# A change to a kernel

A Trainium2 kernel in raw Bass. Each change is traced through the code before it is run; then its result is given, and at the end why.

## The inputs

From the reference program:

~~~python
D_MODEL = 2048
BATCH = 1
SEQ = 1024
DEPTH = 1
DEC_BATCH = 1
DEC_SEQ = 32
PAST_LEN = 512
CHUNK = 64
HEAD_DIM = 64
MIX_WIDTH = D_MODEL
N_HEADS_TOTAL = MIX_WIDTH // HEAD_DIM
H_A = 3 * N_HEADS_TOTAL // 8
H_B = 3 * N_HEADS_TOTAL // 8
H_B_KV = H_B // 3
H_C = N_HEADS_TOTAL - H_A - H_B
W_A = H_A * HEAD_DIM
W_B = H_B * HEAD_DIM
KV_B = H_B_KV * HEAD_DIM
W_C = H_C * HEAD_DIM
SB_BLOCK = 128
WINDOW = 128
B_PREV_CHUNKS = WINDOW // CHUNK
C_PREV_CHUNKS = 8
C_REACH = C_PREV_CHUNKS * CHUNK
REL_CLIP = 128
NORM_EPS = 1e-6
MASK_VALUE = -1e30
SPLIT_SIZES = (W_A, W_A, W_A, W_A, W_B, KV_B, KV_B, W_B, W_C, W_C, W_C, W_C)
D_IN = sum(SPLIT_SIZES)
kernel_name = 'hybrid_streaming_sb_swa_chunkband_step'
_drawn_inputs = setup_inputs
def setup_inputs(seed: int = 0) -> dict:
    key = jax.random.key(seed)
    ks = jax.random.split(key, 14)
    lb, lc = min(WINDOW, PAST_LEN), min(C_REACH, PAST_LEN)
    f32 = jnp.float32
    return {
        'x_prompt': jax.random.normal(ks[0], (BATCH, SEQ, D_MODEL), f32),
        'x_sample': jax.random.normal(ks[1], (DEC_BATCH, DEC_SEQ, D_MODEL), f32),
        'cache_a_k': jax.random.normal(ks[2], (DEPTH, DEC_BATCH, PAST_LEN, H_A, HEAD_DIM), f32),
        'cache_a_v': jax.random.normal(ks[3], (DEPTH, DEC_BATCH, PAST_LEN, H_A, HEAD_DIM), f32),
        'cache_b_k': jax.random.normal(ks[4], (DEPTH, DEC_BATCH, lb, H_B_KV, HEAD_DIM), f32),
        'cache_b_v': jax.random.normal(ks[5], (DEPTH, DEC_BATCH, lb, H_B_KV, HEAD_DIM), f32),
        'cache_c_k': jax.random.normal(ks[6], (DEPTH, DEC_BATCH, lc, H_C, HEAD_DIM), f32),
        'cache_c_v': jax.random.normal(ks[7], (DEPTH, DEC_BATCH, lc, H_C, HEAD_DIM), f32),
        'norm_pre': 1.0 + 0.1 * jax.random.normal(ks[8], (DEPTH, D_MODEL), f32),
        'norm_post': 1.0 + 0.1 * jax.random.normal(ks[9], (DEPTH, D_MODEL), f32),
        'w_in': jax.random.normal(ks[10], (DEPTH, D_MODEL, D_IN), f32) * D_MODEL ** -0.5,
        'w_out': jax.random.normal(ks[11], (DEPTH, MIX_WIDTH, D_MODEL), f32) * MIX_WIDTH ** -0.5,
        'attn_sinks': 0.5 * jax.random.normal(ks[12], (DEPTH, H_B), f32),
        'rel_bias': 0.1 * jax.random.normal(ks[13], (DEPTH, H_C, 2 * REL_CLIP + 1), f32),
    }
def setup_inputs(seed=0):
    import zlib
    import numpy as np
    out = dict(_drawn_inputs(seed))
    spreads = {}
    factors = {'attn_sinks': 6.947, 'rel_bias': 7.318}
    for name, (base, spread) in spreads.items():
        noise = np.random.default_rng([zlib.crc32(name.encode()), seed]).standard_normal(out[name].shape)
        drawn = base * np.exp(spread * noise) if base else spread * noise
        out[name] = jnp.asarray(drawn.astype(out[name].dtype))
    for name, factor in factors.items():
        out[name] = (out[name] * factor).astype(out[name].dtype)
    return out
~~~

## The kernel

This version passes the check below. Parts that the changes do not touch are left out, as marked.

~~~python
from contextlib import ExitStack
import concourse.bass as bass
import numpy as np
from concourse import mybir
F32, F32R, BF16 = mybir.dt.float32, mybir.dt.float32r, mybir.dt.bfloat16
ALU, ACT, AX = mybir.AluOpType, mybir.ActivationFunctionType, mybir.AxisListType
P = 128
D = 2048
KT = D // P
SEQ, DEC, PAST = 1024, 32, 512
TOK = SEQ + DEC
GROUPS = 3
# ... lines 13 to 29 left out
PIECE = 512
RING = 4
# ... lines 32 to 143 left out
def act_plan():
# ... lines 145 to 158 left out
    for pos in range(4):
        plan += [(out_piece_at(pos) + 3.4, "out_hi", 0, pos), (mixed_at(LOAD_OF[KORD[pos]]) + 2.6 + 0.6 * pos, "mixed_hi", 0, pos)]
# ... lines 161 to 170 left out
def dve_plan():
# ... lines 172 to 177 left out
            if kind == "a":
                plan += [(s + 1.2, "cap", u, i), (s + 2.3, "stick", u, i)]
            else:
                plan += [(s + 0.35 * pace(u, i), "biased", u, i), (s + pace(u, i), "normed", u, i)]
        if kind != "a":
            plan.append((START[u][0] + 0.1, "bias", u, 0))
        plan += [(gate_at(u) - 0.1 + 1.2 * n, "gate", u, n) for n in range(3)]
        if kind != "b":
            plan += [(group_end_at(u, k) + 0.6, "mix", u, k) for k in range(3)]
        else:
            plan.append((max(unit_end_at(u), gate_at(u) + 2.3) + 0.9, "mix", u, 0))
    for pos in range(4):
        plan += [(out_piece_at(pos) + 4.2, "out_lo", 0, pos), (mixed_at(LOAD_OF[KORD[pos]]) + 3.4 + 0.6 * pos, "mixed_lo", 0, pos)]
    return sorted(plan, key=lambda e: e[0])
def sp_plan():
    plan = [(piece_at(T, q), "piece", T, q) for T in range(1, TILES) for q in range(4)]
    for u in range(NU):
        if NEW_KV[u]:
            plan += [(TURNS["keys", u] + 1.6, "store_keys", u, 0), (TURNS["values", u] + 1.6, "store_values", u, 0),
                     (TURNS["rows", u] + 1.4, "store_rows", u, 0),
                     (SLOT[u] + 3.0, "cache_keys", u, 0), (SLOT[u] + 4.0, "cache_values", u, 0)]
        if UNITS[u][0] != "a":
            plan.append((bias_at(u), "bias", u, 0))
        plan.append((max(unit_end_at(u), gate_at(u) + 2.3) + 1.6, "store_mixed", u, 0))
    plan += [(out_piece_at(pos), "out_piece", 0, pos) for pos in range(4)]
    plan += [(mixed_at(n), "load_mixed", 0, n) for n in range(len(MIXED_LOADS))]
    return sorted(plan, key=lambda e: e[0])
KORD = [0, 1, 2, 3, 4, 5, 6, 7, 8, 12, 13, 14, 15, 9, 10, 11]
MIXED_LOADS = ((0, 1), (1, 4), (4, 8), (8, 9), (12, 16), (9, 10), (10, 12))
# ... lines 207 to 213 stand in the diff
TILES_BEFORE = [sum(len(TOKSETS[g]) for g, _ in CHUNKS[:c]) for c in range(len(CHUNKS) + 1)]
def build(nc, x_prompt, x_sample, cache_a_k, cache_a_v, cache_b_k, cache_b_v, cache_c_k, cache_c_v,
          norm_pre, norm_post, w_in, w_out, attn_sinks, rel_bias, alibi,
          y_prompt, y_sample, ak_p, av_p, ak_s, av_s, bk_p, bv_p, bk_s, bv_s, ck_p, cv_p, ck_s, cv_s):
    ctx = ExitStack()
    with ctx:
        ORIGIN, FLOATS = 16512, 53060
        ctx.enter_context(nc.sbuf_tensor("whole", [P, FLOATS], F32))
        at = [0]
        def place(name, shape, dt, floats, offset=None):
            if offset is None:
                offset = at[0]
                at[0] += floats
                assert at[0] <= FLOATS, at[0]
            return nc.alloc_sbuf_tensor_at(name, shape, dt, offset=ORIGIN + 4 * offset)
        def sem(name):
            return ctx.enter_context(nc.semaphore(name))
        ACT_N = KT * TOK
        act_hi_t = place("act_hi", [P, ACT_N + P - DEC], F32R, ACT_N + P - DEC)
        act_lo_t = place("act_lo", [P, ACT_N + P - DEC], F32R, ACT_N + P - DEC)
        act_hi = act_hi_t[:, 0:ACT_N].rearrange("p (k t) -> p k t", k=KT)
        act_lo = act_lo_t[:, 0:ACT_N].rearrange("p (k t) -> p k t", k=KT)
        res_hi = place("res_hi", [P, KT, TOK], F32, 0, 0)
        res_lo = place("res_lo", [P, KT, TOK], F32, 0, ACT_N + P - DEC)
        ring0 = at[0]
        w_raw = place("w_raw", [P, RING, PIECE], F32, RING * PIECE)
        w_lo = place("w_lo", [P, RING, PIECE], F32R, 0, ring0)
        w_hi = place("w_hi", [P, RING, PIECE], F32R, RING * PIECE)
        mask_c = place("mask_c", [P, 512], F32, 512)
# ... lines 243 to 283 left out
        def bank(b, n=512, r=P, c=0):
            return ps[0:r, 512 * b + c:512 * b + c + n]
        def z_bank(key):
            return 3 + 2 * SETS[key][0]
        def head_bank(u, i, h):
            return 3 + 2 * h if UNITS[u][0] == "c" else z_bank((u, i)) + h
        def wait_turned(eng, key):
            for side in SETS[key]:
                eng.wait_ge(set_free[side], SET_USE[key, side])
        X = 3
        O_BANK = 7
        mixed_d = nc.dram_tensor("mixed_scratch", (D, TOK), F32, kind="Internal").ap()
        ext_d = nc.dram_tensor("rel_ext", (H_C, 384), F32, kind="Internal")
        toep_d = nc.dram_tensor("rel_toeplitz", (H_C, P, 2 * P), F32, kind="Internal").ap()
        x_in = [sem(f"x_in{i}") for i in range(3)]
        gain_in = sem("gain_in")
        x_sq, x_var, x_std, x_rstd, x_norm = (sem(n) for n in ("x_sq", "x_var", "x_std", "x_rstd", "x_norm"))
        xt_done, x_hi, x_lo = sem("xt_done"), sem("x_hi"), sem("x_lo")
        consts, zeroed = sem("consts"), sem("zeroed")
        rel_in, ext_made, ext_out, toep_out = sem("rel_in"), sem("ext_made"), sem("ext_out"), sem("toep_out")
        raw_in = [sem(f"raw_in{i}") for i in range(RING)]
        hi_made, lo_made, piece_used = sem("hi_made"), sem("lo_made"), sem("piece_used")
        proj_done, proj_out = sem("proj_done"), sem("proj_out")
        kc_in, vc_in = sem("kc_in"), sem("vc_in")
        k_stored, v_stored, cache_moved = sem("k_stored"), sem("v_stored"), sem("cache_moved")
        z_ready = sem("z_ready")
        set_free = [sem("set_free0"), sem("set_free1")]
        e_ready, e_capped, l_ready, sp_ready, sum_ready, t_ready, w_ready, carry_ready = (
            sem(n) for n in ("e_ready", "e_capped", "l_ready", "sp_ready", "sum_ready", "t_ready", "w_ready", "carry_ready"))
        s_biased, p_exp, den_made, p_normed = (sem(n) for n in ("s_biased", "p_exp", "den_made", "p_normed"))
        wt_done, pv_done = sem("wt_done"), sem("pv_done")
        gate_exp, gate_capped, gate_ln, gate_sum, gate_sig, gate_made, mix_made, mix_stored = sem("gate_exp"), sem("gate_capped"), sem("gate_ln"), sem("gate_sum"), sem("gate_sig"), sem("gate_made"), sem("mix_made"), sem("mix_stored")
        o_kept = sem("o_kept")
# ... lines 317 to 322 stand in the diff
        yv_sum, yv_var, yv_std, yv_rstd = (sem(n) for n in ("yv_sum", "yv_var", "yv_std", "yv_rstd"))
        res_in = [sem("res_in0"), sem("res_in1")]
        late_res_in = [sem(f"late_res_in{i}") for i in range(5)]
        fin_made, y_stored, late_stored = sem("fin_made"), sem("y_stored"), sem("late_stored")
        w_in_v = w_in[0].rearrange("(k p) c -> p k c", p=P)
        w_out_v = w_out[0].rearrange("(k p) c -> p k c", p=P)
        CONSTS = 9
        PARTS_OUT = {"a": ((PAST, SEQ), (0, PAST), (SEQ, TOK)), "c": ((0, PAST), (PAST, SEQ), (SEQ, TOK))}
        PARTS_OUT["b"] = PARTS_OUT["c"]
        def step_no(u, i):
            return STEP0[u] + i + 1
        def band_no(u, i):
            return BAND0[u] + i + 1
        def head_no(u, t):
            return HEAD0[u] + t + 1
        def pv_no(u, n):
            return PV0[u] + n + 1
        def late_res(j):
            return (res_hi, res_lo)[j // 2][:, 8 * (j % 2):8 * (j % 2) + 8, P:3 * P]
        def mix_no(u, k):
# ... lines 343 to 348 stand in the diff
            kind = UNITS[u][0]
            if m < TT:
                n = m + 1 if kind == "a" else min(m + 1, 2 if kind == "b" else 5)
                return [(None, m + 1 - n + c, P) for c in range(n)]
            return [(c, None, P) for c in range(1 if kind == "b" else 4)] + [(None, TT, DEC)]
        def unit_cols(what, u):
            kind, i, r = UNITS[u]
            base = {"a": dict(q=A_Q, k=A_K, v=A_V, g=A_G), "b": dict(q=B_Q, k=B_K, v=B_V, g=B_G),
                    "c": dict(q=C_Q, k=C_K, v=C_V, g=C_G)}[kind][what]
            if kind == "b" and what in "qg":
                h0 = 2 * REP * i + r
                return [base + DH * h0, base + DH * (h0 + REP)]
            return [base + P * i]
        def caches_of(u):
            kind, i, r = UNITS[u]
            return {"a": (cache_a_k, cache_a_v), "b": (cache_b_k, cache_b_v), "c": (cache_c_k, cache_c_v)}[kind]
        def cache_blocks(u):
            return 1 if UNITS[u][0] == "b" else 4
        def units_of(kv):
            return [u for u in range(NU) if KV[u] == kv]
        def half_of(j, half):
            tt = TOKSETS[1][j]
            rows = rows_of(tt)
            o = y[0:rows, j, 1024 * half:1024 * half + 1024]
            if tt < TT:
                return o.rearrange("p (k c) -> p k c", c=256), late_res(j)[:, 4 * half:4 * half + 4, :]
            return o, x_res[half][0:rows, :]
        block = ctx.enter_context(nc.Block())
        @block.sync
        def _(sp):
# ... lines 379 to 456 left out
            def out_piece(c, pos):
                g, n = CHUNKS[c]
                pc = P3 + KT * c + pos
                if pos >= RING:
                    sp.wait_ge(piece_used, 3 * TILES + (KT - 1) * c + pos - 3)
# ... lines 462 to 465 left out
                elif pos < 3:
                    sp.wait_ge(piece_used, 3 * TILES + (KT - 1) * c - 2 + pos)
                else:
                    sp.wait_ge(y_done, TILES_BEFORE[c])
                sp.dma_start(w_raw[:, pc % RING, :], w_out_v[:, KORD[pos], PIECE * n:PIECE * n + PIECE]).then_inc(raw_in[pc % RING], 16)
            def mixed_load(n):
# ... lines 472 to 483 left out
                sp.dma_start(act_lo[:, k0:k1, :].bitcast(F32),
# ... lines 485 to 494 left out
                elif what == "store_rows":
                    wait_turned(sp, ("rows", u))
                    store_sample(u, 0)
                    store_sample(u, 1)
                elif what == "cache_keys":
                    sp.wait_ge(k_stored, 32 * (KV[u] + 1))
                    cache_in(u, 0)
                elif what == "cache_values":
                    if u:
                        sp.wait_ge(pv_done, PV0[u])
                    cache_in(u, 1)
                elif what == "bias":
                    bias_load(u)
                elif what == "store_mixed":
                    store_mixed(u)
                elif what == "out_piece":
                    out_piece(0, n)
                elif what == "load_mixed":
                    mixed_load(n)
            def gain_chunk(c):
                n = CHUNKS[c][1]
                if c >= 2:
                    sp.wait_ge(y_out, TILES_BEFORE[c - 1])
                sp.dma_start(post_gain[c % 2], norm_post[0, PIECE * n:PIECE * n + PIECE].partition_broadcast(P)).then_inc(post_in[c % 2], 16)
            def late_residual(j):
                tt = TOKSETS[1][j]
                if tt < TT:
                    sp.wait_ge(y_done, TILES_BEFORE[NCH])
                    sp.dma_start(late_res(j), x_prompt[0, P * tt:P * tt + P, :].rearrange("p (k c) -> p k c", c=256)).then_inc(late_res_in[j], 16)
# ... lines 524 to 529 stand in the diff
                tt, half = divmod(e, 2)
                c = slice(1024 * half, 1024 * half + 1024)
                if tt < TT:
                    sp.dma_start(x_res[half], x_prompt[0, P * tt:P * tt + P, c]).then_inc(res_in[half], 16)
                else:
# ... lines 535 to 546 stand in the diff
            late_residual(4)
            for j, tt in enumerate(TOKSETS[1]):
                for half in (0, 1):
                    c = slice(1024 * half, 1024 * half + 1024)
                    sp.wait_ge(fin_made, 2 * tt + half + 1)
                    if tt < TT:
                        sp.dma_start(y_prompt[0, P * tt:P * tt + P, c], y[:, j, c]).then_inc(late_stored, 16)
                    else:
                        sp.dma_start(y_sample[0, :, c], y[0:DEC, j, c]).then_inc(late_stored, 16)
        @block.tensor
        def _(pe):
            mm = nc.tensor.matmul
            def x_tile(t):
                rows = rows_of(t)
                for g in range(4):
                    pe.wait_ge(x_norm, t + 1)
                    if t:
                        pe.wait_ge(x_lo, 4 * t + g - 3)
                    for c in range(4):
                        last = nc.tensor.transpose(bank(X + g, rows, P, rows * c),
                                                   x_t[t % 3][0:rows, P * (4 * g + c):P * (4 * g + c) + P],
                                                   ident[0:rows, 0:rows])
                    last.then_inc(xt_done, 1)
            def product(g, q):
                for kk in range(4):
                    k = 4 * q + kk
                    wh, wl = w_hi[:, q, P * kk:P * kk + P], w_lo[:, q, P * kk:P * kk + P]
                    ah, al = act_hi[:, k, GN * g:GN * g + GN], act_lo[:, k, GN * g:GN * g + GN]
                    mm(bank(g, GN), wh, ah, start=(k == 0), stop=False)
                    mm(bank(g, GN), wh, al, start=False, stop=False)
                    last = mm(bank(g, GN), wl, ah, start=False, stop=(k == KT - 1))
# ... lines 578 to 614 left out
            def stick_scores(u, i):
                m, k0, w = A_STEPS[i]
                zb, keys = z_bank((u, i)), kT[KV[u] % 2]
                if m < TT:
                    diagonal = k0 + w == P * (m + 1)
                    if diagonal:
                        for h in range(2):
                            mm(bank(zb + h, P, P, w - P), ident_b[:, :], mask_b[:, :], start=True, stop=False, skip_group_check=True)
                    for h in range(2):
                        hp = slice(DH * h, DH * h + DH)
                        last = mm(bank(zb + h, w), qT[hp, P * m:P * m + P], keys[hp, k0:k0 + w],
                                  start=not diagonal, stop=True, skip_group_check=True)
                else:
                    cached_keys_in(u)
                    mm(bank(zb + 1, DEC, 2 * DEC), ident_b[:, 0:2 * DEC], mask_s[:, :], start=True, stop=False, skip_group_check=True)
                    mm(bank(zb, PAST, 2 * DEC), qbd[:, :], kcT, start=True, stop=True, skip_group_check=True)
                    last = mm(bank(zb + 1, DEC, 2 * DEC), qbd[:, :], keys[:, SEQ:TOK], start=False, stop=True, skip_group_check=True)
                last.then_inc(z_ready, 1)
            def band_scores(u, m):
# ... lines 634 to 643 left out
                for src, k0, w, c in parts:
                    for h in range(2):
                        hp = slice(DH * h, DH * h + DH)
                        last = mm(bank(head_bank(u, m, h), w, rows, c), qT[hp, P * m:P * m + rows], src[hp, k0:k0 + w],
# ... lines 648 to 650 left out
            def stick_turn(u, i):
                m, k0, w = A_STEPS[i]
                zb, s = z_bank((u, i)), stick[(STEP0[u] + i) % 2]
                if m < TT:
                    for h in range(2):
                        for c in range(w // P):
                            last = nc.tensor.transpose(bank(zb + h, P, P, P * c), s[:, w * h + P * c:w * h + P * c + P], ident[:, :])
                else:
                    r = 2 * DEC
                    for c in range(4):
                        nc.tensor.transpose(bank(zb, r, P, r * c), s[0:r, P * c:P * c + P], ident[0:r, 0:r])
                    last = nc.tensor.transpose(bank(zb, r, DEC, r * 4), s[0:r, PAST:PAST + DEC], ident[0:r, 0:r])
                last.then_inc(wt_done, 1)
            def band_turn(u, m):
                rows = rows_of(m)
                for h in range(2):
                    pe.wait_ge(p_normed, head_no(u, 2 * m + h))
                    p = b_s[(STEP0[u] + m) % 2][:, h, :] if UNITS[u][0] == "b" else c_s[h]
                    for n, (_, _, keys) in enumerate(blocks_of(u, m)):
                        last = nc.tensor.transpose(bank(head_bank(u, m, h), rows, keys, rows * n), p[0:rows, P * n:P * n + keys],
# ... lines 671 to 685 left out
            def stick_values(u, i):
# ... lines 687 to 691 left out
                if m < TT:
                    c = P * (m % 4)
                    n = w // P
                    for b in range(n):
                        for h in range(2):
                            hp = slice(DH * h, DH * h + DH)
                            last = mm(ps[hp, 512 * O_BANK + c:512 * O_BANK + c + P], v_nat[KV[u] % 2][:, k0 // P + b, hp],
# ... lines 699 to 701 left out
                else:
                    cached_values_in(u)
                    blks = blocks_of(u, m)
                    for b, blk in enumerate(blks):
                        for h in range(2):
                            hp = slice(DH * h, DH * h + DH)
                            c = 2 * DEC * b + DEC * h
                            last = mm(ps[hp, 512 * O_BANK:512 * O_BANK + DEC], value_rows(u, blk, h), wt[:, c:c + DEC],
                                      start=(b == 0), stop=(b == len(blks) - 1), skip_group_check=True)
                last.then_inc(pv_done, 1)
            def band_values(u, m):
                kind = UNITS[u][0]
                o_free(u, m)
                if m == 0:
                    values_in(u)
                if m == TT:
                    cached_values_in(u)
                rows, blks = rows_of(m), blocks_of(u, m)
                c = P * (m % 4)
                for b, blk in enumerate(blks):
                    for h in range(2):
                        hp = slice(DH * h, DH * h + DH)
                        pt = b_pt[(PV0[u] + m) % 2][:, 256 * h:256 * h + 256] if kind == "b" else c_pt[h]
                        last = mm(ps[hp, 512 * O_BANK + c:512 * O_BANK + c + rows], value_rows(u, blk, h),
                                  pt[:, rows * b:rows * b + rows],
                                  start=(b == 0), stop=(b == len(blks) - 1), skip_group_check=True)
                last.then_inc(pv_done, 1)
            def turn_blocks(zb, src):
                for n in range(8):
                    last = nc.tensor.transpose(bank(zb + n // 4, P, P, P * (n % 4)), src[:, P * n:P * n + P], ident[:, :])
                last.then_inc(z_ready, 1)
            def out_mm(c, pos, j):
                g, n = CHUNKS[c]
                k, s = KORD[pos], TILES_BEFORE[c] + j
                slot = (P3 + KT * c + pos) % RING
                if pos == 0 and s >= 8:
                    pe.wait_ge(y_out, s - 7)
                elif pos == 0 and s < 3:
# ... lines 740 to 748 stand in the diff
                    last.then_inc(piece_used, 1)
            pe.wait_ge(consts, CONSTS)
            for t in range(TT + 1):
                x_tile(t)
                if t in (3, 6):
                    first_project(t // 3 - 1)
            first_project(GROUPS - 1)
            for _, what, u, n in pe_plan():
                if what == "product":
                    project(u, n)
                elif what == "scores":
                    set_ready((u, n))
                    if n == 0:
                        operands_in(u)
                    if UNITS[u][0] == "a":
                        stick_scores(u, n)
                    else:
                        band_scores(u, n)
                elif what == "turn" and UNITS[u][0] == "a":
                    pe.wait_ge(w_ready, step_no(u, n))
                    stick_turn(u, n)
                elif what == "turn":
                    band_turn(u, n)
                elif what == "values":
                    wait_turned(pe, (u, n))
                    if UNITS[u][0] == "a":
                        stick_values(u, n)
                    else:
                        band_values(u, n)
# ... lines 778 to 785 left out
                elif what == "turn_rows":
                    set_ready(("rows", u))
                    pe.wait_ge(proj_out, 3 * TILE_OF["v", u] + 3)
                    zb = z_bank(("rows", u))
                    nc.tensor.transpose(bank(zb, P, DEC), kT[KV[u] % 2][:, SEQ:TOK], ident[:, :])
                    nc.tensor.transpose(bank(zb, P, DEC, P), tmp[:, SEQ:TOK], ident[:, :]).then_inc(z_ready, 1)
                elif what == "turn_cache":
                    set_ready(("cache", u))
                    pe.wait_ge(kc_in, 16 * (KV[u] + 1))
                    zb = z_bank(("cache", u))
                    for b in range(cache_blocks(u)):
                        last = nc.tensor.transpose(bank(zb, P, P, P * b), kc[:, b, :], ident[:, :])
                    last.then_inc(z_ready, 1)
                elif what == "output":
                    pe.wait_ge(mx_lo, n + 1)
                    pe.wait_ge(lo_made, P3 + n + 1)
                    for j in range(3):
                        out_mm(0, n, j)
            pe.wait_ge(o_kept, kept_no(NU - 1, 2))
            wait_turned(pe, (NU - 1, STEPS["b"] - 2))
            wait_turned(pe, (NU - 1, STEPS["b"] - 1))
            for pos in range(LEAD):
                out_mm(0, pos, 3)
            for c, (g, n) in enumerate(CHUNKS):
                tiles = len(TOKSETS[g])
                by_tile = LAST_PIECES if c + 1 == len(CHUNKS) else 0
                for pos in range(0 if c else LEAD, KT - by_tile):
                    if c == 0:
                        pe.wait_ge(mx_lo, pos + 1)
                    pe.wait_ge(lo_made, P3 + KT * c + pos + 1)
                    for j in range(tiles):
# ... lines 817 to 824 stand in the diff
            fn = nc.scalar.activation
            def x_std_of(t):
                rows = rows_of(t)
                act.wait_ge(x_in[t % 3], 16 * (t // 3 + 1))
                fn(squares_x[0:rows, :], x_t[t % 3][0:rows, :], ACT.Square, accum_out=ssq[0:rows, t:t + 1]).then_inc(x_sq, 1)
                act.wait_ge(x_var, t + 1)
                fn(std_x[0:rows, t % 3:t % 3 + 1], var[0:rows, t:t + 1], ACT.Sqrt).then_inc(x_std, 1)
            def x_high(t):
                rows = rows_of(t)
                for g in range(4):
                    act.wait_ge(xt_done, 4 * t + g + 1)
                    fn(act_hi[:, 4 * g:4 * g + 4, P * t:P * t + rows],
                       bank(X + g, 4 * rows).rearrange("p (k t) -> p k t", k=4), ACT.Copy).then_inc(x_hi, 1)
            def high(T, q):
                act.wait_ge(raw_in[q], RAW[T])
                fn(w_hi[:, q, :], w_raw[:, q, :], ACT.Copy).then_inc(hi_made, 1)
            x_std_of(0)
            for t in range(TT + 1):
                if t < TT:
                    x_std_of(t + 1)
                x_high(t)
                if t == 1:
                    for q in range(4):
                        high(0, q)
            act.preload_act_table_set("natural_log_exp_and_others")
            def stick_view(ap, u, i):
                m, k0, w = A_STEPS[i]
                if m < TT:
                    return ap[:, 0:2 * w].rearrange("p (h k) -> p h k", h=2)
# ... lines 854 to 860 left out
            def turned_out(u, i):
# ... lines 862 to 865 left out
                if kind == "a":
# ... lines 867 to 870 left out
                    if m < TT:
                        last = fn(stick_view(wt, u, i), z_view(u, i), ACT.Copy)
                    else:
                        r = 2 * DEC
                        fn(wt[:, 0:4 * r], bank(zb, 4 * r), ACT.Copy)
                        last = fn(wt[0:DEC, 4 * r:5 * r], bank(zb, r, DEC, 4 * r), ACT.Copy)
                elif kind == "c":
                    if PV0[u] + i:
                        act.wait_ge(pv_done, PV0[u] + i)
                    for h in range(2):
                        zh = head_bank(u, i, h)
                        if i < TT:
                            nk = P * len(blocks_of(u, i))
                            last = fn(c_pt[h][:, 0:nk], bank(zh, nk), ACT.Copy)
                        else:
                            fn(c_pt[h][:, 0:4 * DEC], bank(zh, 4 * DEC), ACT.Copy)
                            last = fn(c_pt[h][0:DEC, 4 * DEC:5 * DEC], bank(zh, DEC, DEC, 4 * DEC), ACT.Copy)
                        if h == 0:
                            last.then_inc(set_free[0], 1)
                else:
# ... lines 891 to 894 left out
                    if m < TT:
                        nk = P * len(blocks_of(u, m))
                        last = fn(pt[:, :, 0:nk], z[:, :, 0:nk], ACT.Copy)
                    else:
                        fn(pt[:, :, 0:DEC], z[:, :, 0:DEC], ACT.Copy)
                        last = fn(pt[0:DEC, :, DEC:2 * DEC], z[0:DEC, :, DEC:2 * DEC], ACT.Copy)
                last.then_inc(set_free[SETS[key][-1]], 1)
            def softmax(u, i):
# ... lines 903 to 906 left out
                for h in range(2):
# ... lines 908 to 910 left out
                    fn(s, s, ACT.Exp, bias=neg_max[0:rows, t:t + 1], scale=-1.0,
                       accum_out=row_sum[0:rows, t:t + 1]).then_inc(p_exp, 1)
            def out_high(c, pos):
                pc = P3 + KT * c + pos
                act.wait_ge(raw_in[pc % RING], RAW[TILES - 1] + 16 * (pc // 4 - TILES + 1))
                fn(w_hi[:, pc % RING, :], w_raw[:, pc % RING, :], ACT.Copy).then_inc(hi_made, 1)
            def mixed_hi(pos):
                k = KORD[pos]
                act.wait_ge(mixed_in[LOAD_OF[k]], 16)
                fn(act_hi[:, k, :], act_lo[:, k, :].bitcast(F32), ACT.Copy).then_inc(mx_hi, 1)
            for _, what, u, n in act_plan():
# ... lines 922 to 928 left out
                elif what == "exp":
# ... lines 930 to 932 left out
                    fn(stick_view(stick[(STEP0[u] + n) % 2], u, n), z_view(u, n), ACT.Exp).then_inc(e_ready, 1)
                elif what == "ln":
                    act.wait_ge(e_capped, step_no(u, n))
                    e = stick_view(stick[(STEP0[u] + n) % 2], u, n)
                    fn(e, e, ACT.Ln, bias=1.0).then_inc(l_ready, 1)
                elif what == "weights":
                    act.wait_ge(t_ready, step_no(u, n))
                    e = stick_view(stick[(STEP0[u] + n) % 2], u, n)
                    fn(e, e, ACT.Exp).then_inc(w_ready, 1)
# ... lines 942 to 945 left out
                elif what == "gate":
                    if n == 0:
                        act.wait_ge(proj_out, 3 * TILE_OF["g", u] + 3)
                        fn(tmp, gT, ACT.Exp, scale=-1.0).then_inc(gate_exp, 1)
                    elif n == 1:
                        act.wait_ge(gate_capped, u + 1)
                        fn(tmp, tmp, ACT.Ln, bias=1.0).then_inc(gate_ln, 1)
                    else:
                        act.wait_ge(gate_sum, u + 1)
                        fn(tmp, tmp, ACT.Exp, scale=-1.0).then_inc(gate_sig, 1)
                elif what == "keep":
# ... lines 957 to 960 left out
                    fn(oT[:, a:b], bank(O_BANK, b - a), ACT.Copy).then_inc(o_kept, 1)
                elif what == "keys":
# ... lines 963 to 965 left out
                    fn(k_nat[:, 0:8, :], ps[:, 512 * z_bank(key):512 * z_bank(key) + 1024].rearrange("p (b c) -> p b c", b=8),
                       ACT.Copy).then_inc(set_free[SETS[key][0]], 1)
                elif what == "values":
                    act.wait_ge(z_ready, Z_COUNT[key])
                    if KV[u] >= 2:
                        act.wait_ge(v_stored, 32 * (KV[u] - 1))
                        act.wait_ge(pv_done, PV0[units_of(KV[u] - 2)[-1] + 1])
                    fn(v_nat[KV[u] % 2][:, 0:8, :], ps[:, 512 * z_bank(key):512 * z_bank(key) + 1024].rearrange("p (b c) -> p b c", b=8),
                       ACT.Copy).then_inc(set_free[SETS[key][0]], 1)
                elif what == "rows":
                    act.wait_ge(z_ready, Z_COUNT[key])
                    if KV[u]:
                        act.wait_ge(k_stored, 32 * KV[u])
                    if KV[u] >= 2:
                        act.wait_ge(v_stored, 32 * (KV[u] - 1))
                    fn(k_nat[0:DEC, 8, :], bank(z_bank(key), P, DEC), ACT.Copy)
                    fn(v_nat[KV[u] % 2][0:DEC, 8, :], bank(z_bank(key), P, DEC, P), ACT.Copy).then_inc(set_free[SETS[key][0]], 1)
                elif what == "cache":
                    act.wait_ge(z_ready, Z_COUNT[key])
                    n_keys = P * cache_blocks(u)
                    fn(kcT[:, 0:n_keys], bank(z_bank(key), n_keys), ACT.Copy).then_inc(set_free[SETS[key][0]], 1)
            def std_of(tt):
                rows = rows_of(tt)
                act.wait_ge(yv_var, tt + 1)
                fn(std_y[0:rows, tt:tt + 1], var_y[0:rows, tt:tt + 1], ACT.Sqrt).then_inc(yv_std, 1)
            def squares(c, j):
                g, n = CHUNKS[c]
                s, tt = TILES_BEFORE[c] + j, TOKSETS[g][j]
                rows = rows_of(tt)
# ... lines 995 to 1002 stand in the diff
            act.wait_ge(k_stored, 32 * (NA + NB + NC))
            act.wait_ge(v_stored, 32 * (NA + NB + NC))
            for c, (g, n) in enumerate(CHUNKS):
                tiles = len(TOKSETS[g])
                last_chunk = c + 1 == len(CHUNKS)
                for pos in range(KT - 1):
                    if pos == KT - 2 and not last_chunk:
                        if c == NCH:
                            act.wait_ge(y_stored, 16 * len(TOKSETS[0]))
                        squares(c, 0)
                    following_high(c, pos)
                    if c == 0 and pos + 4 < KT:
                        mixed_hi(pos + 4)
# ... lines 1016 to 1021 stand in the diff
                        std_of(TOKSETS[1][j - 1])
                if last_chunk:
                    std_of(TOKSETS[1][-1])
                following_high(c, KT - 1)
        @block.vector
        def _(dve):
            v = nc.vector
            v.memset(act_hi_t[:, ACT_N:].bitcast(F32), 0.0)
            v.memset(act_lo_t[:, ACT_N:].bitcast(F32), 0.0).then_inc(zeroed, 1)
            v.memset(qbd[:, :], 0.0).then_inc(zeroed, 1)
            dve.wait_ge(rel_in, 16)
            v.tensor_copy(ext[:, 0:P], tab[:, 2 * CLIP:2 * CLIP + 1].broadcast_to([H_C, P])).then_inc(ext_made, 1)
            v.tensor_copy(ext[:, P:P + 2 * CLIP], tab[:, 2 * CLIP - 1::-1]).then_inc(ext_made, 1)
            dve.wait_ge(gain_in, 16)
            def refined_rstd(r, var_, s, n):
                t = newton[0:r.shape[0], :]
                v.reciprocal(r, r).then_inc(s, 1)
                dve.wait_ge(s, 4 * n + 1)
                v.scalar_tensor_tensor(t, r, var_, r, ALU.mult, ALU.mult).then_inc(s, 1)
                dve.wait_ge(s, 4 * n + 2)
                v.tensor_scalar(t, t, -0.5, 1.5, ALU.mult, ALU.add).then_inc(s, 1)
                dve.wait_ge(s, 4 * n + 3)
                v.tensor_tensor(r, r, t, ALU.mult).then_inc(s, 1)
                dve.wait_ge(s, 4 * n + 4)
            def x_scale(t):
                rows = rows_of(t)
                r, var_ = std_x[0:rows, t % 3:t % 3 + 1], var[0:rows, t:t + 1]
                dve.wait_ge(x_sq, t + 1)
# ... lines 1050 to 1054 left out
            def x_low(t):
                rows = rows_of(t)
                for g in range(4):
                    dve.wait_ge(x_hi, 4 * t + g + 1)
                    v.tensor_tensor(act_lo[:, 4 * g:4 * g + 4, P * t:P * t + rows],
                                    bank(X + g, 4 * rows).rearrange("p (k t) -> p k t", k=4),
                                    act_hi[:, 4 * g:4 * g + 4, P * t:P * t + rows].bitcast(F32),
                                    ALU.subtract).then_inc(x_lo, 1)
            def low(pc):
                slot = pc % RING
                dve.wait_ge(hi_made, pc + 1)
                v.tensor_tensor(w_lo[:, slot, :], w_raw[:, slot, :], w_hi[:, slot, :].bitcast(F32), ALU.subtract).then_inc(lo_made, 1)
# ... lines 1067 to 1074 left out
            def tile_out(T, g):
# ... lines 1076 to 1082 left out
                if what != "q":
                    v.tensor_copy(d, bank(g, GN)).then_inc(proj_out, 1)
# ... lines 1085 to 1092 left out
                v.tensor_scalar(d, bank(g, GN), SCALE, None, ALU.mult).then_inc(proj_out, 1)
# ... lines 1094 to 1103 left out
            def mix(u, k):
# ... lines 1105 to 1112 left out
                v.tensor_tensor(gT[:, a:b], bank(O_BANK, b - a), gT[:, a:b], ALU.mult).then_inc(mix_made, 1)
            def stick_chain(u, i):
# ... lines 1115 to 1136 left out
                v.tensor_tensor(both, z, both, ALU.subtract).then_inc(t_ready, 1)
            def biased(u, i):
# ... lines 1139 to 1148 left out
                for h in range(2):
                    t = 2 * m + h
                    z = bank(head_bank(u, i, h), nk, rows)
# ... lines 1152 to 1188 left out
            def mixed_lo(pos):
                k = KORD[pos]
                dve.wait_ge(mx_hi, pos + 1)
                v.tensor_tensor(act_lo[:, k, :], act_lo[:, k, :].bitcast(F32), act_hi[:, k, :].bitcast(F32),
                                ALU.subtract).then_inc(mx_lo, 1)
# ... lines 1194 to 1220 left out
            def with_gain(c, j):
                g, n = CHUNKS[c]
                s = TILES_BEFORE[c] + j
                rows = rows_of(TOKSETS[g][j])
                dve.wait_ge(post_in[c % 2], 16 * (c // 2 + 1))
                dve.wait_ge(y_sq, s + 1)
                v.tensor_tensor(y[0:rows, j, PIECE * n:PIECE * n + PIECE], bank(s % 8, 512, rows),
                                post_gain[c % 2][0:rows, :], ALU.mult).then_inc(y_out, 1)
            def variance(tt):
                vy = var_y[0:rows_of(tt), tt:tt + 1]
                v.tensor_reduce(vy, ssq_y[0:rows_of(tt), 4 * tt:4 * tt + 4], AX.X, ALU.add).then_inc(yv_sum, 1)
                dve.wait_ge(yv_sum, tt + 1)
                v.tensor_scalar(vy, vy, 1.0 / D, EPS, ALU.mult, ALU.add).then_inc(yv_var, 1)
            def scale_of(tt):
                dve.wait_ge(yv_std, tt + 1)
                refined_rstd(std_y[0:rows_of(tt), tt:tt + 1], var_y[0:rows_of(tt), tt:tt + 1], yv_rstd, tt)
            def finish(j, half):
                tt = TOKSETS[0][j]
                if half == 0:
                    scale_of(tt)
                cols = slice(1024 * half, 1024 * half + 1024)
                dve.wait_ge(y_out, TILES_BEFORE[NCH - 1] + j + 1)
                dve.wait_ge(res_in[half], 16 * (j + 1))
                v.scalar_tensor_tensor(y[:, j, cols], y[:, j, cols], std_y[:, tt:tt + 1], x_res[half], ALU.mult, ALU.add).then_inc(fin_made, 1)
            def finish_late(j):
                tt = TOKSETS[1][j]
                scale_of(tt)
                dve.wait_ge(y_out, TILES_BEFORE[2 * NCH - 1] + j + 1)
                dve.wait_ge(late_res_in[j], 16)
# ... lines 1250 to 1257 stand in the diff
                last_chunk = c + 1 == len(CHUNKS)
                for pos in range(KT - 1):
                    if pos == KT - 2 and not last_chunk:
                        with_gain(c, 0)
# ... lines 1262 to 1267 stand in the diff
                    with_gain(c, j)
                    if last_chunk:
                        variance(TOKSETS[1][j])
                        if j:
                            finish_late(j - 1)
                if last_chunk:
                    finish_late(tiles - 1)
                following_low(c, KT - 1)
                if c == NCH - 1:
                    for tt in TOKSETS[0]:
                        variance(tt)
        @block.gpsimd
        def _(pool):
            gp = nc.gpsimd
            gp.dma_start(tab, rel_bias[0]).then_inc(rel_in, 16)
            gp.memset(ident[:, :], 0.0).then_inc(consts, 1)
            gp.memset(ident_b[:, :], 0.0).then_inc(consts, 1)
            gp.memset(mask_b[:, :], NEG).then_inc(consts, 1)
            gp.memset(mask_s[:, :], NEG).then_inc(consts, 1)
            pool.wait_ge(consts, 4)
            for m in (ident, ident_b):
                gp.affine_select(out=m[:, :], in_=m[:, :], compare_op=ALU.not_equal, fill=1.0, base=0,
                                 pattern=[[-1, P]], channel_multiplier=1).then_inc(consts, 1)
            gp.affine_select(out=mask_b[:, :], in_=mask_b[:, :], compare_op=ALU.is_ge, fill=0.0, base=0,
                             pattern=[[1, P]], channel_multiplier=-1).then_inc(consts, 1)
            gp.affine_select(out=mask_s[:, :], in_=mask_s[:, :], compare_op=ALU.is_ge, fill=0.0, base=DEC,
                             pattern=[[1, DEC]], channel_multiplier=-1).then_inc(consts, 1)
            pool.wait_ge(consts, 8)
            gp.affine_select(out=mask_s[0:DEC, :], in_=mask_s[0:DEC, :], compare_op=ALU.is_ge, fill=0.0, base=0,
# ... lines 1297 to 1344 left out
~~~

## The check

Each version is built for the chip and then run in the instruction-level simulator with its race detector on. The run must end, and the outputs must be finite and agree with the reference within bounds. A version can fail by a data race, a semaphore race, a deadlock, NaN or inf, wrong values, a read of memory that it has not written, or a refusal by the build. The simulator fills memory that was never written with NaN and refuses most reads of bytes that still belong to an earlier tile.

## Change 1, to the kernel above

~~~diff
--- before.py
+++ after.py
@@ -207,7 +207,8 @@
 LOAD_OF = {k: n for n, (a, b) in enumerate(MIXED_LOADS) for k in range(a, b)}
 TOKSETS = ((0, 1, 2, 3), (4, 5, 6, 7, 8))
 NCH = D // PIECE
-LAST_PIECES = 4
+LATE = 8
+LAST_PIECES = LATE + RING
 LEAD = 3
 P3 = 4 * TILES
 CHUNKS = [(g, n) for g in range(2) for n in range(NCH)]
@@ -317,6 +318,8 @@
         c_bias_in, b_bias_in = sem("c_bias_in"), [sem("b_bias_in0"), sem("b_bias_in1")]
         bias_made = sem("bias_made")
         mixed_in = [sem(f"mixed_in{i}") for i in range(len(MIXED_LOADS))]
+        late_in = [sem(f"late_in{i}") for i in range(LATE)]
+        late_hi, late_lo = sem("late_hi"), sem("late_lo")
         mx_hi, mx_lo = sem("mx_hi"), sem("mx_lo")
         post_in = [sem("post_in0"), sem("post_in1")]
         y_done, y_sq, y_out = sem("y_done"), sem("y_sq"), sem("y_out")
@@ -343,6 +346,10 @@
             return 3 * u + k + 1 if u < B0 else 3 * B0 + u - B0 + 1
         def kept_no(u, k):
             return 3 * (u - B0) + k + 1
+        def late_part(t, i):
+            return t[:, 4 * (i % 4):4 * (i % 4) + 4, 3 * P * (i // 4):3 * P * (i // 4) + P]
+        def piece_view(ap):
+            return ap.rearrange("p (k c) -> p k c", c=P)
         def rows_of(t):
             return P if t < TT else DEC
         def blocks_of(u, m):
@@ -524,6 +531,11 @@
                 else:
                     sp.wait_ge(fin_made, 2 * len(TOKSETS[0]))
                     sp.dma_start(x_res_all[0:DEC, :], x_sample[0]).then_inc(late_res_in[j], 16)
+            def late_piece(i):
+                sp.wait_ge(y_done, TILES_BEFORE[NCH])
+                g, n = CHUNKS[-1]
+                sp.dma_start(late_part(res_lo, i),
+                             piece_view(w_out_v[:, KORD[KT - LATE + i], PIECE * n:PIECE * n + PIECE])).then_inc(late_in[i], 16)
             def residual(e):
                 if e >= 2:
                     sp.wait_ge(fin_made, e - 1)
@@ -535,12 +547,14 @@
                     sp.dma_start(x_res[half][0:DEC, :], x_sample[0, :, c]).then_inc(res_in[half], 16)
             for c, (g, n) in enumerate(CHUNKS):
                 gain_chunk(c)
-                for pos in range(RING, KT):
+                for pos in range(RING, KT if c + 1 < len(CHUNKS) else KT - LATE):
                     out_piece(c, pos)
                     if c == NCH and pos >= 8:
                         residual(pos - 8)
                     if c == NCH + 1 and pos in (7, 9, 11, 13):
                         late_residual(pos // 2 - 3)
+                    if c == NCH + 2 and pos < RING + LATE:
+                        late_piece(pos - RING)
                 if c + 1 < len(CHUNKS):
                     for pos in range(RING):
                         out_piece(c + 1, pos)
@@ -740,9 +754,13 @@
                     pe.wait_ge(proj_out, 3 * (TILES - 1) + s + 1)
                 t0 = TOK * k + P * TOKSETS[g][j]
                 th, tl = act_hi_t[:, t0:t0 + P], act_lo_t[:, t0:t0 + P]
-                mm(bank(s % 8), th, w_hi[:, slot, :], start=(pos == 0), stop=False)
-                mm(bank(s % 8), th, w_lo[:, slot, :], start=False, stop=False)
-                last = mm(bank(s % 8), tl, w_hi[:, slot, :], start=False, stop=(pos == KT - 1))
+                out, wh, wl = bank(s % 8), w_hi[:, slot, :], w_lo[:, slot, :]
+                if c + 1 == len(CHUNKS) and pos >= KT - LATE:
+                    i = pos - KT + LATE
+                    out, wh, wl = piece_view(out), late_part(act_hi, i), late_part(act_lo, i)
+                mm(out, th, wh, start=(pos == 0), stop=False)
+                mm(out, th, wl, start=False, stop=False)
+                last = mm(out, tl, wh, start=False, stop=(pos == KT - 1))
                 if pos == KT - 1:
                     last.then_inc(y_done, 1)
                 elif j == len(TOKSETS[g]) - 1:
@@ -817,8 +835,10 @@
                         out_mm(c, pos, j)
                 for j in range(tiles):
                     for pos in range(KT - by_tile, KT):
-                        if j == 0:
+                        if j == 0 and pos < KT - LATE:
                             pe.wait_ge(lo_made, P3 + KT * c + pos + 1)
+                        elif j == 0:
+                            pe.wait_ge(late_lo, pos - KT + LATE + 1)
                         out_mm(c, pos, j)
         @block.scalar
         def _(act):
@@ -995,8 +1015,11 @@
                 act.wait_ge(y_done, s + 1)
                 fn(y[0:rows, j, PIECE * n:PIECE * n + PIECE], bank(s % 8, 512, rows), ACT.Square,
                    accum_out=ssq_y[0:rows, 4 * tt + n:4 * tt + n + 1]).then_inc(y_sq, 1)
+            def late_high(i):
+                act.wait_ge(late_in[i], 16)
+                fn(late_part(act_hi, i), late_part(res_lo, i), ACT.Copy).then_inc(late_hi, 1)
             def following_high(c, pos):
-                if pos + RING < KT:
+                if pos + RING < (KT if c + 1 < len(CHUNKS) else KT - LATE):
                     out_high(c, pos + RING)
                 elif c + 1 < len(CHUNKS):
                     out_high(c + 1, pos + RING - KT)
@@ -1016,6 +1039,8 @@
                     if c == NCH and pos == 0:
                         for tt in TOKSETS[0]:
                             std_of(tt)
+                    if c == NCH + 2 and KT - LATE - 2 <= pos < KT - 2:
+                        late_high(pos - KT + LATE + 2)
                 for j in range(0 if last_chunk else 1, tiles):
                     squares(c, j)
                     if last_chunk and j:
@@ -1250,8 +1275,12 @@
                 for half in (0, 1):
                     o, r = half_of(j, half)
                     v.scalar_tensor_tensor(o, o, std_y[0:rows_of(tt), tt:tt + 1], r, ALU.mult, ALU.add).then_inc(fin_made, 1)
+            def late_low(i):
+                dve.wait_ge(late_hi, i + 1)
+                v.tensor_tensor(late_part(act_lo, i), late_part(res_lo, i), late_part(act_hi, i).bitcast(F32),
+                                ALU.subtract).then_inc(late_lo, 1)
             def following_low(c, pos):
-                if KT * c + pos + RING < KT * len(CHUNKS):
+                if KT * c + pos + RING < KT * len(CHUNKS) - LATE:
                     low(P3 + KT * c + pos + RING)
             for c, (g, n) in enumerate(CHUNKS):
                 tiles = len(TOKSETS[g])
@@ -1262,6 +1291,8 @@
                     following_low(c, pos)
                     if c == 0 and pos + 4 < KT:
                         mixed_lo(pos + 4)
+                    if c == NCH + 2 and KT - LATE - 2 <= pos < KT - 2:
+                        late_low(pos - KT + LATE + 2)
                     if c == NCH and 4 <= pos < 4 + 2 * len(TOKSETS[0]):
                         finish((pos - 4) // 2, pos % 2)
                 for j in range(0 if last_chunk else 1, tiles):
~~~

### Trace

1. The diff, hunk by hunk.
 - Constants: `LATE = 8`, `LAST_PIECES = LATE + RING` = 12 (was 4).
 - Semaphores: eight `late_in`, plus `late_hi` and `late_lo`.
 - Helpers: `late_part(t, i)` takes 4 k-rows × 128 columns of an act/res tensor, and `piece_view` splits 512 columns into 4 × 128.
 - SP: `late_piece(i)` loads w_out rows of the last chunk into `late_part(res_lo, i)`; the ring loop stops at `KT - LATE` = 8 in the last chunk; late pieces are issued in chunk `NCH + 2` = 6, pos 4 to 11.
 - PE: `out_mm` takes its moving operand from act_hi/act_lo late parts for chunk 7, pos ≥ 8; the tail loop waits on `late_lo` there.
 - ACT: `late_high` writes `late_part(act_hi, i)`; `following_high` is bounded by 8; calls come in chunk 6, pos 6 to 13.
 - DVE: `late_low` rewrites `late_part(act_lo, i)` in place; `following_low` is bounded by 120; same positions.

2. Shapes. NCH = 2048/512 = 4, so there are 8 chunks and `CHUNKS[-1]` is (1, 3). `late_part` is [128, 4, 128], 512 floats, equal to PIECE. For i = 0..3 it covers rows 4i..4i+3, columns 0:128. For i = 4..7 it covers the same row groups at columns 384:512. `piece_view(out)` is [128, 4, 128] within one 2 KiB bank, 512 output columns. The moving operand is F32R in SBUF and dim 0 steps partitions, so the operand form is legal.

3. Does a late part hit the late residuals? `late_res(j)` uses columns `P:3 * P`, that is 128:384 of res_hi/res_lo. Late parts use 0:128 and 384:512. They are disjoint. All these columns lie in group 0's tokens 0:512, and `sp.wait_ge(y_done, TILES_BEFORE[NCH])` waits for 16 finished tiles, which is every group 0 tile.

4. Ring and counts in chunk 7. SP loads pos 4..7 with `range(RING, KT - LATE)`; pos 0..3 come from the end of chunk 6. `following_high` at pos 0..3 makes pieces 4..7 and stops. `following_low` tests 112 + pos + 4 < 120, so also pos 0..3. PE consumes pos 0..3 piece by piece (`KT - by_tile` = 4) and then holds pos 4..7 in the four slots while looping over j. Loads of 4..7 need pieces 0..3 used, and the first loop finishes those before the tail. No cycle appears here.

5. The late chain's waits. `late_in[i]` gets 16 once and ACT waits for 16. `late_hi` and `late_lo` count one per i, in i order. PE waits `late_lo` ≥ pos − 7 at j = 0, so pos 8 needs 1 and pos 15 needs 8. Since `late_low(i)` waits for `late_high(i)`, both halves exist before use. Each counter has one incrementing engine. The rows loaded are `KORD[8 + i]` and the stationary k is `KORD[pos]` with i = pos − 8, so weights and activations pair.

6. In-place split. DMA puts raw weights in res_lo, the same bytes as act_lo (`place("res_lo", ..., 0, ACT_N + P - DEC)`). ACT copies them to act_hi and DVE subtracts over identical bytes and addresses. That is an element-for-element in-place operation; no shifted overlap.

7. Which columns does group 1 still read? `TOKSETS[1]` is (4, 5, 6, 7, 8). `out_mm` has `t0 = TOK * k + P * TOKSETS[g][j]` and `th, tl = act_hi_t[:, t0:t0 + P], act_lo_t[:, t0:t0 + P]`. For tiles 4..7 this is columns 512..1023 of row k: disjoint from every late part. For tile 8, t0 = 1056k + 1024 and the slice ends at 1056k + 1152, while row k ends at 1056k + 1056. The matmul therefore reads 32 columns of row k and then columns 0:96 of row k + 1. The padding `ACT_N + P - DEC` exists for k = 15. So group 1 does read columns 0:96 of rows 1..15, in every chunk from 4 to 7, and `y_done` ≥ 16 does not cover those reads. `late_res` beginning at column 128 stays clear of them; `late_part` with i < 4 does not.

8. Is the write ordered against those reads by another wait? In chunk 6, SP does `out_piece(c, pos)` and then `late_piece(pos - RING)`. At pos 4, `out_piece` waits `piece_used` ≥ 3·TILES + 15·6 + 1. A chunk adds 15 increments (pos 0..14, on the last j), so that value means chunk 6 pos 0 is done and nothing more. `late_piece(0)` then writes act_lo rows 0..3, columns 0:128.
 PE next runs chunk 6, pos 1, k = 1. At j = 4, `tl` spans 2080..2207, which is row 1 columns 1024..1055 and row 2 columns 0..95. Pos 2 (k = 2) reads row 3 columns 0..95. `late_piece(0)` writes both of those ranges. PE's `lo_made` waits concern ring pieces only, and no PE wait on `late_in` exists. The queue order of SP does not bind a DMA to PE, so this DMA write and the PE read have no order.

9. More trips. `late_piece(1)` at pos 5 has pos ≤ 1 done and writes rows 4..7, read by k = 3..6 at pos 3..6. `late_piece(2)` at pos 6 writes rows 8..11, read by k = 7..10; k = 9 and 10 are at pos 13 and 14 by KORD. `late_piece(3)` writes rows 12..15, read by k = 11..14. Every one of i = 0..3 overlaps with pending reads. For i ≥ 4, columns 384:512 are outside 0:96, so those close.

10. ACT's writes to act_hi. `late_high(0)` follows `following_high(6, 6)`, which waits for piece 10, whose load waited for pos 6 used; its rows are by then read for chunk 6. `late_high(3)` at pos 9 has only pos ≤ 9 proven, yet k = 13 at pos 10 still reads row 14 columns 0:96 of act_hi. That is a second unordered pair, and `late_low(3)` makes another on act_lo.

11. Effect on values. Tile 8's stationary columns 32..127 produce output partitions 32..127, and `squares` and `with_gain` use `rows_of(8)` = 32 rows. Disturbed bytes reach only unused partitions, so the results themselves would survive. The check, however, runs with a race detector.

12. Weighing. Steps 2 to 6 find sizes, counts and pairing sound; semaphore growth is ten, and the total cannot be formed. Step 8 is met on any schedule: the late weight DMA writes columns 0:96 of act_lo rows that the tile 8 matmul of chunk 6 still reads, with no wait between. The forecast is a data race, between `late_piece(0)` and the matmuls at chunk 6, pos 1 and 2.

Verdict before the run: it fails with a data race (chance of passing: 6 in 100).

### Result

The version failed with a data race.

~~~text
RaceCondition: Single-core race (core 0)
WRITE(res_lo_52) without proper synchronization with prior op READ(act_lo_50) which is PE instruction #12156, but this WRITE is only synchronized with PE instructions through #12141. The current op is SDMA packets on HWDGE queue of SP (qSPDynamicHW) engines 0,1,2,3,4,5,6,7,8,9,10,11,12,13,14,15 (#537 on engine 0).
Prior Instruction I-14784 :  PE Matmult out=[dt.float32@ps_set+3072:[[4096, 128], [1, 512]]] in=[dt.float32r@w_hi_55_set+512:[[2048, 128], [1, 512]], dt.float32r@act_lo_50_set+2080:[[16992, 128], [1, 128]]] start_tensor_calc=False stop_tensor_calc=False tile_size=(128, 128) tile_position=(0, 0)  update:S[piece_used]++1
Current Instruction I-1051 :  SP DMACopy wait:S[y_done]>=16 out=[dt.float32@res_lo_52_set:[[16896, 128], [1056, 4], [1, 128]]] in=[dt.float32@in_w_out_dram_set+2098688:[[2048, 128], [128, 4], [1, 128]]] queue=qSPDynamicHW mode=Copy oob_is_err=True cce_op=AluOpType.bypass single_packet=False ant_dge_precooked=True  update:S[late_in0]+=16
~~~

## Trying a fix

Steps 7 and 8 found it: the unordered write is `late_piece(0)` into `res_lo_52`, and PE #12156 is chunk 6's tile 8 read at `act_lo_50_set+2080`, past #12141. Free columns cannot hold every late part, so the repair narrows that stationary to `rows_of`, closing step 10's pairs too.

~~~diff
--- before.py
+++ after.py
@@ -754,6 +754,7 @@
                     pe.wait_ge(proj_out, 3 * (TILES - 1) + s + 1)
                 t0 = TOK * k + P * TOKSETS[g][j]
-                th, tl = act_hi_t[:, t0:t0 + P], act_lo_t[:, t0:t0 + P]
-                out, wh, wl = bank(s % 8), w_hi[:, slot, :], w_lo[:, slot, :]
+                rows = rows_of(TOKSETS[g][j])
+                th, tl = act_hi_t[:, t0:t0 + rows], act_lo_t[:, t0:t0 + rows]
+                out, wh, wl = bank(s % 8, 512, rows), w_hi[:, slot, :], w_lo[:, slot, :]
                 if c + 1 == len(CHUNKS) and pos >= KT - LATE:
                     i = pos - KT + LATE
~~~

Tile 8 now reads columns 1024 to 1055 only, so group 1 never touches columns 0:512, and the `y_done` wait covers group 0's reads. `squares` and `with_gain` already take 32 partitions, so nothing reads the unwritten ones. No count or space changes. The new risk is an F32R matmul with 32 stationary columns, which the build might refuse, or a later race on the late parts that this one hid. A pass is likely. Chance of passing: 85 in 100.

The patched version passed the check.

The run confirms that the 32-column matmuls build and that the check reports no race with all eight late parts in place; it was not run on a chip. The patch cures the fault for the check, adds no wait, and gives up only tile 8's 128-column width. The forecast's "group 1 never touches columns 0:512" is too wide: the last chunk's matmuls read the late parts there as moving operands.

## Why change 1 failed

The deciding rule, from the message, is that a DMA write must be ordered after earlier PE reads of the same bytes, even reads whose products nobody uses. The original kernel had the same overread, but its `late_res` starts at column 128.

By the code, a chip's outputs would survive: the disturbed stationary columns feed output partitions 32..127, while `with_gain` and `squares` use 32 rows.

On a chip. Only the checker objects to this; by the code and the pages no harm to the result on a chip follows (not run).

The trace in hindsight. Steps 7 and 8 decided it: the 32 + 96 column split, and the proof that `piece_used` covers pos 0 only. Both hold. The pairs of step 9 for i = 1..3 and the `late_high(3)` and `late_low(3)` pairs of step 10 are consistent with the code but were not reported. The patched version has none of them, since tile 8's stationary slice now ends with its row. Its pass also supports the pairing and counts of steps 4 and 5, with `LATE` still at 8. Step 11 rests on the code, not on a run of a chip.

To carry over. When a change reuses part of a buffer thought to be dead, compute the full extent of each remaining read, including a short last tile read at full width that spills into the next row. Then find a wait that covers those reads, narrow the read to the columns it needs, or put the new data where no remaining read reaches.
